# A change to a kernel

A Trainium2 kernel in raw Bass. Each change is traced through the code before it is run; then its result is given, and at the end why.

## The inputs

From the reference program:

~~~python
D_MODEL = 1024
BATCH = 1
SEQ = 512
DEPTH = 1
CHUNK = 64
EPS = 1e-6
A_HEADS = 8
A_KV_HEADS = 2
A_HEAD_DIM = 64
A_GROUP = A_HEADS // A_KV_HEADS
A_WINDOW = 128
A_WINDOW_CHUNKS = A_WINDOW // CHUNK
REL_BUCKETS = 32
REL_MAX_DIST = 128
B_HEADS = 4
B_KEY_DIM = 128
B_VAL_DIM = 128
B_CONV = 4
B_CONV_CH = 2 * B_HEADS * B_KEY_DIM + B_HEADS * B_VAL_DIM
MEM_LEN = 256
X_HEADS = 4
X_HEAD_DIM = 128
N_GROUPS = 4
EXPERTS_PER_GROUP = 8
N_EXPERTS = N_GROUPS * EXPERTS_PER_GROUP
TOP_K_IN_GROUP = 2
D_EXPERT = 256
IN_SIZES = (A_HEADS * A_HEAD_DIM, A_KV_HEADS * A_HEAD_DIM, A_KV_HEADS * A_HEAD_DIM,
            B_HEADS * B_KEY_DIM, B_HEADS * B_KEY_DIM, B_HEADS * B_VAL_DIM, B_HEADS * B_VAL_DIM,
            B_HEADS, B_HEADS, D_MODEL, D_MODEL)
IN_COLS = sum(IN_SIZES)
kernel_name = "hybrid_swa_gdn_hmoe_block"
~~~

The reference program's inputs, by name, type and shape:

~~~text
x: float32 [1, 512, 1024]
mem: float32 [1, 256, 1024]
rel_bias_table: float32 [32, 8]
norm_mix_g: float32 [1, 1024]
w_in: float32 [1, 1024, 4872]
a_sink: float32 [1, 8]
b_conv_w: float32 [1, 4, 1536]
b_A_log: float32 [1, 4]
b_dt_bias: float32 [1, 4]
b_norm_g: float32 [1, 128]
w_up_a: float32 [1, 512, 1024]
w_up_b: float32 [1, 512, 1024]
w_out: float32 [1, 1024, 1024]
norm_x_g: float32 [1, 1024]
norm_mem_g: float32 [1, 1024]
w_cq: float32 [1, 1024, 512]
w_ck: float32 [1, 1024, 512]
w_cv: float32 [1, 1024, 512]
w_co: float32 [1, 512, 1024]
norm_ffn_g: float32 [1, 1024]
w_group_router: float32 [1, 1024, 4]
b_group_router: float32 [1, 4]
w_expert_router: float32 [1, 1024, 32]
b_expert_router: float32 [1, 32]
w_exp_gate: float32 [1, 32, 1024, 256]
w_exp_up: float32 [1, 32, 1024, 256]
w_exp_down: float32 [1, 32, 256, 1024]
norm_final_g: float32 [1024]
~~~

## The kernel

This version passes the check below. Parts that the changes do not touch are left out, as marked.

~~~python
import itertools
from contextlib import ExitStack
import numpy as np
import concourse.bass as bass
from concourse import mybir
F32 = mybir.dt.float32
F32R = mybir.dt.float32r
I32 = mybir.dt.int32
ALU = mybir.AluOpType
ACT = mybir.ActivationFunctionType
AX = mybir.AxisListType.X
P = 128
T = 512
# ... lines 14 to 17 left out
A_HEADS, A_DIM, WIN = 8, 64, 64
A_KEYS = 3 * WIN
BIAS_W = 192
B_HEADS = 4
# ... lines 22 to 35 left out
BLOCK = 16
BANKS = 8
TURN = 32
# ... lines 39 to 49 left out
K_ID, K_INCL, K_STRICT, K_ONES, K_SEED, K_LEVEL = 0, 1, 2, 3, 4, 5
K_COLS = (K_LEVEL + 2) * P
K_BLOCK = K_COLS
# ... lines 53 to 61 left out
def constants():
# ... lines 63 to 68 left out
    for n, b in enumerate(LEVELS[:2]):
        blk = i // b
        m = ((blk[:, None] % 2 == 1) & (blk[None, :] == blk[:, None] - 1)).astype(np.float32)
        c[:, (K_LEVEL + n) * P:(K_LEVEL + n + 1) * P] = m
    column_of, row_of = 4 * (i[:, None] % 32 // 8) + i[None, :] // 32, i[None, :] % BLOCK
    c[:, K_SEED * P:(K_SEED + 1) * P] = column_of == row_of
    c[:, K_BLOCK:K_BLOCK + P // BLOCK] = i[:, None] // BLOCK == np.arange(P // BLOCK)
# ... lines 76 to 85 left out
    nf = np.maximum(n, 1).astype(np.float32)
    large = exact + (np.log(nf / exact).astype(np.float32) / np.float32(np.log(128 / exact)) * (nb - exact)).astype(np.int32)
    bucket = np.where(rel > 0, nb, 0) + np.where(n < exact, n, np.minimum(large, nb - 1))
    c[bucket, K_BUCKET + np.arange(BIAS_W - 1)] = 1.0
# ... lines 90 to 97 stand in the diff
        return 1
    return 2 if k in ("u", "S") else 0
def job_order():
    jobs = [("vec",)] + [("hT", "mix", t, q) for t in range(NT) for q in range(2)]
# ... lines 102 to 107 left out
            jobs.append(("ss", i // 10))
        if i in (7, 11):
            jobs.append(("st", i // 11))
    jobs += [("ab_k",), ("z", 1, 0), ("ab",), ("z", 1, 1), ("gcum",)]
# ... lines 112 to 118 stand in the diff
            for c in (a, b):
                out.append(("PX", c, n))
        for c in (a, b):
            out += [("ks", c), ("o1", c)] * (c > 0) + [("u", c)] + [("S", c)] * (c < NT - 1) + [("o2", c)]
        return out
    delta = chunk_pair(0, 1) + chunk_pair(2, 3)
    pieces = [("gp", f, kk) if kk < KD - 1 else ("ga", f) for f in range(8) for kk in range(KD)]
    for job in delta:
# ... lines 127 to 132 left out
    pt = [[("pt", t, g) for g in range(4 if t else 2)] for t in range(NT)]
    jobs += sc[0] + [("gb", 0)] + sc[1] + [("gb", 1), ("gb", 2)] + pt[0] + sc[2] + [("gb", 3), ("pv", 0)]
    jobs += pt[1] + sc[3] + [("gb", 4)] + [("ty", c) for c in range(NT)] + [("pv", 1)] + pt[2] + [("gb", 5), ("pv", 2), ("gb", 6), ("gb", 7)]
    jobs += pt[3] + [("hT", "mem", t, q) for t in range(NM) for q in range(2)] + [("pv", 3)]
# ... lines 137 to 140 left out
    turn = [[("hT", "x", t, q) for t in range(NT)] for q in range(2)]
    jobs += [("wp", 1, 0), ("wp", 1, 1), turn[0][0], ("wp", 1, 2), turn[0][1], ("wp", 1, 3), turn[0][2]]
    jobs += [("wo", 1, 0), turn[0][3], ("wo", 1, 1), turn[1][0], ("wo", 1, 2), turn[1][1], ("wo", 1, 3), turn[1][2]]
    jobs += [("ck", 0, 0), turn[1][3], ("ck", 0, 1), ("ck", 1, 0), ("cq", 0), ("cq", 1), ("ck", 1, 1)] + [("xs", t, 0) for t in range(NT)]
    jobs += [("cq", 2), ("xp", 0, 0), ("xp", 1, 0), ("cq", 3), ("xw", 0), ("xw", 1)]
    jobs += [("xs", 0, 1), ("xs", 1, 1), ("xp", 2, 0), ("xp", 3, 0), ("xs", 2, 1), ("xw", 2), ("xw", 3), ("xp", 0, 1), ("xp", 1, 1), ("xv", 0)]
    jobs += [("xs", 3, 1), ("xp", 2, 1), ("xv", 1), ("co", 0, 0), ("xv", 2), ("co", 1, 0), ("xp", 3, 1), ("co", 0, 1), ("xv", 3)]
    turn = [[("hT", "ffn", t, q) for q in range(2)] for t in range(NT)]
    jobs += [turn[0][0], ("co", 1, 1), turn[0][1], turn[1][0], ("co", 2, 0), turn[1][1], ("rt", 0), ("co", 2, 1), ("rt", 1), ("pos", 0)]
    jobs += turn[2] + [("co", 3, 0), ("pos", 1), ("rt", 2), ("hT", "ffn", 3, 0), ("co", 3, 1), ("ra", 3), ("kr", 0), ("hT", "ffn", 3, 1), ("pos", 2), ("kr", 1), ("rt", 3)]
    jobs += [("g0", 0), ("g0", 1), ("pos", 3), ("g0", 2), ("g0", 3), ("ls",), ("gt",), ("most",)]
    return jobs
PARTIAL = ("gp", "wp", "g0", "ra", "xw")
# ... lines 154 to 160 stand in the diff
def split(job):
    return job[0] in ("conv", "z", "ak", "aq", "gp", "ga", "gb", "ua", "ub", "wp", "wo", "cq", "co")
def low_in_place(c):
    return c[0] in ("ua", "ub") or c == ("wo", 0) or (c[0] == "w_in" and (c[1] < C_BQ or c[1] >= C_GA))
def emptied_by(job):
    if job == ("g0", NT - 1):
        return "act"
    if job[0] in PARTIAL or job[0] == "kr":
        return None
    if job in COPIED_BY_DVE:
        return "dve"
    return "act" if job[0] in ON_ACT or job[:2] == ("hT", "ffn") else "dve"
def chunks_of(job):
# ... lines 174 to 178 left out
    if k == "aq":
        return [("w_in", C_AQ + 128 * (job[1] // 2))]
    if k in ("ak", "av"):
        return [("w_in", C_AK)]
    if k in ("gp", "ga"):
        return [("w_in", C_GA + 256 * (job[1] // 2))]
    if k == "gb":
# ... lines 186 to 199 left out
def program(nc, x, mem, rel_bias_table, norm_mix_g, w_in, a_sink, b_conv_w, b_A_log, b_dt_bias, b_norm_g,
# ... lines 201 to 204 left out
    at = {job: n for n, job in enumerate(jobs)}
    nth = {}
    for who in ("act", "dve"):
        for n, job in enumerate(j for j in jobs if emptied_by(j) == who):
# ... lines 209 to 212 left out
    for job in jobs:
# ... lines 214 to 218 left out
    for job in jobs:
# ... lines 220 to 225 left out
    for job in jobs:
# ... lines 227 to 234 left out
    for n, job in enumerate((("kk", 0), ("PX", 0, 1), ("kk", 2), ("PX", 2, 1))):
# ... lines 236 to 243 left out
    for n, job in enumerate(jobs):
        gates, routes = at["G", 0] <= n <= at["ga", 7], n >= at["ra", LAST_TILE]
        if job[0] in ("gp", "ga"):
# ... lines 247 to 253 left out
        elif job[0] in LATE_BANKS:
# ... lines 255 to 258 left out
        if job[0] in ("wp", "xw", "ra"):
            unfinished.add(bank_index[job])
        elif job[0] in ("wo", "xv") or job == ("rt", LAST_TILE):
# ... lines 262 to 268 left out
    with ExitStack() as ctx:
        def sb(name, shape, dt=F32):
            return ctx.enter_context(nc.sbuf_tensor(name, shape, dt))
        def sem(name):
            return ctx.enter_context(nc.semaphore(name))
        bank = ctx.enter_context(nc.psum_tensor("bank", [P, BANKS, 512], F32))
        xres = sb("xres", [P, NT, D])
# ... lines 276 to 286 left out
        rt = sb("rt", [P, 1280])
# ... lines 288 to 304 left out
        qkv = cut(12 * T, "p (i t) -> p i t", i=12)
        gate_a = cut(8 * T, "p (i t) -> p i t", i=8)
        gate_b = qkv[:, 0:8, :]
        zs = cut(NT * T, "p (i h d) -> p i h d", i=NT, h=B_HEADS)
        aqT = cut(4 * T, "p (i t) -> p i t", i=4)
        yaT = aqT
        ybT = qkv[:, 8:12, :]
        akT = cut(T)
        av = cut(NT * P, "p (i t) -> p i t", i=NT)
        bias = rows[:, :, :].rearrange("p t d -> p (t d)")[:, 0:A_HEADS * A_KEYS].rearrange("p (h k) -> p h k", h=A_HEADS)
        o_flat = cut(2 * T)
        o_sb = [o_flat[:, T * c:T * c + T].rearrange("p (h l) -> p h l", h=B_HEADS) for c in range(2)]
# ... lines 317 to 319 left out
        work = {}
        work["a"] = cut(2 * T, "p (b h l) -> p b h l", b=2, h=B_HEADS)
        u_sb = cut(T, "p (h l) -> p h l", h=B_HEADS)
        state = cut(T, "p (h l) -> p h l", h=B_HEADS)
        xres_flat = xres[:, :, :].rearrange("p t d -> p (t d)")
        mem_rows = hT[:, 0:4, :].rearrange("p (m k) t -> p m (k t)", m=NM)
        for home, names in ((xres_flat, ("x", "at", "e", "bgk")),
                            (hT[:, :, :].rearrange("p k t -> p (k t)"), ("xt", "bv", "kd", "aqk"))):
            cut = cutter(home, KD * T)
            for name in names:
                work[name] = cut(2 * T, "p (b h l) -> p b h l", b=2, h=B_HEADS)
        work["p"] = work["e"]
# ... lines 332 to 337 stand in the diff
        diag = gate_a[:, 7, :].rearrange("p (t l) -> p t l", t=NT)
        conv_y, conv_th = gate_a[:, 0:2, :], gate_a[:, 2:4, :]
        conv_sq = [gate_a[:, 4, :], gate_a[:, 5, :]] + [aqT[:, n, :] for n in range(4)]
        ss_rows = [akT, av[:, :, :].rearrange("p i t -> p (i t)")]
        memT = arena[:, 10240:12288].rearrange("p (k m) -> p k m", k=KD)
# ... lines 343 to 359 left out
        gated = rt[:, 0:P]
        hid = gated
        gate_th = gated
        hidT = rt[:, P:2 * P]
# ... lines 364 to 369 left out
        a_log, dt_b = cut(B_HEADS), cut(B_HEADS)
# ... lines 371 to 376 left out
        (sp_m, sp_n, g_tok, beta, g_cum, g_last, gam, e_last, e_kd, s_bk, s_bgk, s_kd, s_bv, s_q) = th16
# ... lines 378 to 391 left out
        before = cut(160, "p (t e) -> p t e", t=NT + 1)
# ... lines 393 to 412 left out
        def const(k):
            return cst[:, k * P:(k + 1) * P]
        ident = const(K_ID)
        def over_heads(m):
            return m.rearrange("p (o l) -> p o l", o=1).to_broadcast([P, B_HEADS, P])
        def per_head(s, c, n=P):
            return s[:, 4 * c:4 * c + 4].rearrange("p (h o) -> p h o", o=1).to_broadcast([P, B_HEADS, n])
# ... lines 420 to 439 left out
        cleared = sem("cleared")
# ... lines 441 to 444 left out
        zth_ready, z_ready, zs_ready = sem("zth_ready"), sem("z_ready"), sem("zs_ready")
        ab_ready, ab_exp = sem("ab_ready"), sem("ab_exp")
        g_ready = sem("g_ready")
        cum_ready, cum_exp = sem("cum_ready"), sem("cum_exp")
# ... lines 449 to 455 stand in the diff
        sub_ready, p_exp, sum_ready, prob_ready = sem("sub_ready"), sem("p_exp"), sem("sum_ready"), sem("prob_ready")
        xmax_ready, xprob_ready = sem("xmax_ready"), sem("xprob_ready")
        merged_ready = sem("merged_ready")
        res_ready = sem("res_ready")
# ... lines 460 to 478 left out
        zero_out = sem("zero_out")
        own_made, own_turned, own_token_ready, own_summed = sem("own_made"), sem("own_turned"), sem("own_token_ready"), sem("own_summed")
        root_ready = sem("root_ready")
        step = {k: sem("step_" + k) for k in ("act", "dve", "pool")}
        def steps(eng, own):
# ... lines 484 to 487 left out
            def mark(ins, s=own):
                ins.then_inc(s, 1)
                count(s)
            def after(ins, s=own):
                ins.then_inc(s, 1)
                eng.wait_ge(s, count(s))
            def tell(s):
                eng.sem_inc(s, 1)
                count(s)
            return after, mark, tell, counted
        def job_done(eng, job):
            eng.wait_ge(done, at[job] + 1)
        def job_empty(eng, job):
            eng.wait_ge(emptied[emptied_by(job)], nth[job])
# ... lines 502 to 529 left out
        def half_bank(o, n):
            return o[:, 0:B_HEADS * P // 2].rearrange("p (h m b) -> p h m b", h=B_HEADS, b=LEVELS[n])
# ... lines 532 to 541 left out
        HALF = P // 2
# ... lines 543 to 584 left out
        def chunk_source(c, lo):
            kind, c0 = c
# ... lines 587 to 605 left out
        def _(sp):
# ... lines 607 to 613 left out
            for n, c in enumerate(chunks):
# ... lines 615 to 619 left out
                for v, j in itertools.product(range(2), range(2)) if interleaved(c) else []:
                    dst = chunk(c).rearrange("p (k j v c) -> p k j v c", j=2, v=2, c=HALF)[:, :, j, v, :]
                    src = w_in[0, :, c[1] + 256 * v + HALF * j:c[1] + 256 * v + HALF * j + HALF].rearrange("(k p) c -> p k c", p=P)
                    sp.dma_start(dst, src).then_inc(chunk_in[n % RING], 16)
                for lo in (0, HALF) if not interleaved(c) else []:
                    dst, src = chunk(c)[lo:lo + HALF, :].rearrange("p (k c) -> p k c", k=4 if c[0] in ("ua", "ub", "wo", "co") else 8), chunk_source(c, lo)
                    if n == 0:
                        dst, src = dst[:, 4:KD], src[:, 4:KD]
                    sp.dma_start(dst, src).then_inc(chunk_in[n % RING], 16)
                if n == RING - 1:
                    for dst, src in small:
                        sp.dma_start(dst, src).then_inc(small_in, 16)
                if n == RING + 1:
                    for dst, src in late:
                        sp.dma_start(dst, src).then_inc(late_in, 16)
# ... lines 635 to 680 left out
            with sp.If(most > CAP):
                sp.wait_ge(down_done, EXPERTS)
                sp.wait_ge(listed, 16 * 2 * NT)
                for r, e, n in rounds(sp):
                    sp.wait_ge(more_pe, n * 4 + 1)
                    for lo in (0, CAP):
                        sp.dma_start(y_all[lo:lo + CAP, :], slot_dest.rearrange("(s e) o -> s (e o)", e=EXPERTS)[bass.ds(r * CAP, CAP), :]).then_inc(more_idx_in, 16)
# ... lines 688 to 690 left out
            sp.dma_start(gain_out, norm_final_g.rearrange("(o d) -> o d", o=1).to_broadcast([P, D])).then_inc(gains_in, 16)
# ... lines 692 to 702 left out
        def _(pool):
# ... lines 704 to 726 left out
            for n in range(4):
                s = slice(n * CHUNK_W // 4, (n + 1) * CHUNK_W // 4)
                pool.wait_ge((lead_hi, w_hi)[n // 2], 1)
                after(pool.tensor_tensor(w_low[:, 0, s], lead[:, s], w_high[:, 0, s].bitcast(F32), ALU.subtract), w_lo if n == 3 else step["pool"])
            for t in range(NT):
                low_of_hT("mix", t)
            job_done(pool, ("hT", "mix", NT - 1, 1))
            for job in jobs:
# ... lines 735 to 750 left out
                for c in {("conv", 1): (0, 1), ("z", 1, 0): (0,), ("z", 1, 1): (1,)}.get(job, ()):
# ... lines 752 to 754 left out
                    gains = gain_b.rearrange("p (o l) -> p o l", o=1).to_broadcast([P, 2, P])
                    for t in range(2):
                        after(pool.tensor_tensor(z[:, t], z[:, t], gains, ALU.mult), zs_ready if t else step["pool"])
                if job == ("aq", 0):
                    job_done(pool, ("ak",))
                    after(pool.memset(pt_prev[0:HALF, :, :], 0.0), cleared)
                if k == "G":
# ... lines 762 to 768 stand in the diff
                if k == "xs":
                    _, t, hp = job
                    pool.wait_ge(xmax_ready, xsum_count[job])
                    pr, over = prob[t][:, 2 * hp:2 * hp + 2], xstat[:, 16 * t + 12 + 2 * hp:16 * t + 14 + 2 * hp]
                    after(pool.tensor_tensor(pr, pr, over.rearrange("p (h o) -> p h o", o=1).to_broadcast([P, 2, MEM]), ALU.mult), xprob_ready)
# ... lines 774 to 789 left out
                if k == "rt" and c == 0:
                    after(pool.memset(before[:, 0, :], 0.0))
                if k == "rt" and c != LAST_TILE - 1:
                    totals(c)
                if k == "rt" and c < NT - 1:
# ... lines 795 to 804 left out
            def column(table, rows_of, i, b):
                e = i * UNROLL + b
                return table[rows_of, e:e + 1] if isinstance(i, int) else table[rows_of, bass.ds(e, 1)]
            def gather(i, b):
                if not isinstance(i, int) or i * UNROLL + b >= DEEP:
                    pool.wait_ge(turned, i * UNROLL + (b + 1 - DEEP))
                pool.tensor_copy(idx[b][0:CAP, :], column(idx_all, slice(0, CAP), i, b)).then_inc(idx_set, 1)
# ... lines 812 to 821 left out
            def put(i, b):
                e1 = i * UNROLL + (b + 1)
                pool.tensor_copy(y_idx[b], column(y_all, slice(0, P), i, b)).then_inc(put_set, 1)
# ... lines 825 to 828 left out
            pool.wait_ge(zero_out, 16)
# ... lines 830 to 846 left out
            with pool.If(most > CAP):
# ... lines 848 to 852 left out
                for r, e, n in rounds(pool):
# ... lines 854 to 864 left out
                    pool.tensor_tensor(idx[0][0:CAP, :], y_idx[1][0:CAP, :], idx[1][0:CAP, :], ALU.subtract).then_inc(more_idx, 1)
# ... lines 866 to 874 left out
            for n in range(2):
                own, two = slice(14 + 2 * n, 16 + 2 * n), slice(2 * n, 2 * n + 2)
# ... lines 877 to 885 left out
        def _(pe):
# ... lines 887 to 908 left out
            def emit(job):
                k, o = job[0], bank_of(job)
                oh4 = o.rearrange("p (h l) -> p h l", h=4)
# ... lines 912 to 969 left out
                if job == ("z", 0, 0):
                    pe.wait_ge(w_hi, 1)
                    for t in range(2):
                        to, tok = o[:, 256 * t:256 * t + 256], slice(t * P, (t + 1) * P)
# ... lines 974 to 1001 left out
                if k == "sc":
                    _, t, g = job
                    if t == 0 and g == 0:
                        for need in (("aq", 3), ("ak",)):
                            job_empty(pe, need)
                    n = A_KEYS if t else P
                    first = t * P - WIN if t else 0
                    for i in range(2):
                        j = 2 * g + i
                        for v in range(2):
                            to = bank_of(("sc", t, g + 2 * v))
                            ins = sums(to[:, i * n:(i + 1) * n], [(aqT[HALF * v:HALF * v + HALF, j, t * P:(t + 1) * P],
                                                                  akT[HALF * v:HALF * v + HALF, first:first + n])])
# ... lines 1015 to 1017 left out
                if k == "pt":
                    _, t, g = job
                    pe.wait_ge(prob_ready, t + 1)
                    s, own = scores_of(t), WIN if t else 0
                    for i in range(4):
                        h = 4 * (g % 2) + i
                        if g < 2:
                            ins = pe.transpose(oh4[:, i], s[:, h, own:own + P], ident)
                        else:
                            ins = sums(oh4[HALF:P, i], [(s[:, h, 0:WIN], ident)])
                    return ins
                if k == "pv":
                    t = job[1]
                    job_empty(pe, ("pt", t, 3 if t else 1))
                    job_empty(pe, ("av",))
                    if t == 1:
                        pe.wait_ge(cleared, 4)
                    parts = [(t, pt_own)] + [(t - 1, pt_prev)] * (t > 0)
                    for n, (tile, probs) in enumerate(parts):
                        for v in range(2):
# ... lines 1038 to 1050 stand in the diff
                    for s, v in waits.get(k, []):
                        pe.wait_ge(s, v)
# ... lines 1053 to 1059 stand in the diff
                    if k == "PX":
                        job_empty(pe, ("P", c, job[2]))
                    if k in ("P", "PX") and LEVELS[job[2]] == HALF:
                        for h in range(B_HEADS):
                            if k == "P":
                                ins = sums(half_bank(o, job[2])[HALF:P, h], [(w["at"][0:HALF, h, HALF:P], w["x"][0:HALF, h, 0:HALF])])
                            else:
                                ins = sums(half_bank(o, job[2])[0:HALF, h], [(w["p"][HALF:P, h, 0:HALF], w["xt"][HALF:P, h, HALF:P])])
                        return ins
                    if k == "u" and c:
                        job_empty(pe, ("ks", c))
                    if k in ("o2", "S"):
                        job_empty(pe, ("u", c))
                    for h in range(B_HEADS):
                        pairs = {
                            "G": lambda: [(g_tok[:, 4 * c + h:4 * c + h + 1].to_broadcast([P, P]), const(K_INCL))],
                            "kk": lambda: [(qkv[:, 4 + h, tok], qkv[:, 4 + h, tok])],
                            "qk": lambda: [(qkv[:, 4 + h, tok], qkv[:, h, tok])],
                            "ks": lambda: [(qkv[:, 4 + h, tok], state[:, h])],
                            "P": lambda: [(w["at"][:, h], w["x"][:, h])],
                            "PX": lambda: [(w["p"][:, h], columns(w["xt"], job[2], True)[:, h])],
                            "u": lambda: [(w["xt"][:, h], w["bv"][:, h])],
                            "o1": lambda: [(qkv[:, h, tok], state[:, h])],
# ... lines 1083 to 1089 stand in the diff
                        else:
                            ins = sums(half_bank(o, job[2])[:, h] if k == "PX" else oh4[:, h], pairs[k]())
                    return ins
                if k in ("ua", "ub"):
                    f = job[1]
# ... lines 1095 to 1105 left out
                if k == "ck":
                    job_empty(pe, ("hT", "mem", NM - 1, 1))
                    i = job[2]
                    return sums(o[:, 0:MEM], [(wide(c0)[:, kk, P * i:P * i + P], memT[:, kk, :]) for kk in range(KD)])
                if k == "cv":
                    job_empty(pe, ("hT", "mem", NM - 1, 1))
# ... lines 1112 to 1114 left out
                if k == "cq":
# ... lines 1116 to 1120 left out
                if k == "xs":
# ... lines 1122 to 1210 left out
            def turn(b, s):
# ... lines 1212 to 1235 left out
            def expert(i, b, turn_next, turn_last=False):
# ... lines 1237 to 1243 left out
                pe.transpose(hidT_bank, hid, ident).then_inc(hidT_done, 1)
# ... lines 1245 to 1272 left out
            with pe.If(most > CAP):
                pe.sem_inc(more_pe, 1)
                pe.wait_ge(y_sb, EXPERTS + 2)
                for r, e, n in rounds(pe):
# ... lines 1277 to 1282 left out
                    pe.transpose(hidT_bank, hid, ident).then_inc(more_pe, 1)
# ... lines 1284 to 1303 left out
        def _(act):
            after, _, tell, _ = steps(act, step["act"])
            def copy(o, i, s, scale=1.0):
                after(nc.scalar.activation(o, i, ACT.Copy, scale=scale), s)
            for dst, src in first:
                act.dma_start(dst, src).then_inc(first_in, 16)
# ... lines 1310 to 1320 left out
            def norm_rows(phase, tiles, source):
                base = NORM_TILES[phase]
                for t in range(tiles):
                    dst = rows[:, t % 2, :] if phase != "mem" else o_flat
# ... lines 1325 to 1344 left out
            for n, job in enumerate(jobs):
                k, o = job[0], bank_of(job)
                oh4 = o.rearrange("p (h l) -> p h l", h=4)
# ... lines 1348 to 1359 left out
                if k == "bias":
                    act.wait_ge(biasf_ready, 1)
                    act.dma_start(bias_rows, bias_f[0:A_HEADS, :].rearrange("p (o c) -> p o c", o=1).to_broadcast([A_HEADS, WIN, BIAS_W])).then_inc(bias_out, 16)
                if job == ("conv", 8):
                    act.wait_ge(bias_out, 16)
                    act.wait_ge(cleared, 2)
                    for lo in (0, WIN):
                        src = bass.AP(tensor=bias_rows.tensor, offset=bias_rows.offset + WIN - 1,
                                      ap=[[BIAS_W - 1, WIN], [WIN * BIAS_W, A_HEADS], [1, 2 * WIN]])
                        act.dma_start(bias[lo:lo + WIN, :, lo:lo + 2 * WIN], src).then_inc(bias_in, 16)
                if job == ("conv", 9):
                    act.wait_ge(cleared, 3)
                    none = xres[:, NT - 1, :].rearrange("p (o d) -> p o d", o=1).to_broadcast([P, 8, D])
                    act.dma_start(y_half.rearrange("(p r h) c -> p r (h c)", r=8, h=2), none).then_inc(zero_out, 16)
# ... lines 1374 to 1399 left out
                if k == "aq":
                    copy(aqT[:, c, :], o, e)
                if k == "ak":
                    copy(akT, o, e)
                if k == "av":
                    copy(av[:, :, :], oh4, e)
                if k in ("ga", "gb"):
                    if k == "ga" and c == 0:
                        act.wait_ge(silu_ready, 12)
                        job_done(act, ("ss", 1))
                    after(nc.scalar.activation((gate_a if k == "ga" else gate_b)[:, c, :], o, ACT.Tanh, scale=0.5), e)
# ... lines 1411 to 1418 left out
                if k == "pt":
                    g = c
                    if g < 2:
                        copy(pt_own[:, 4 * g:4 * g + 4, :], oh4, e)
                    else:
                        copy(pt_prev[HALF:P, 4 * (g - 2):4 * (g - 2) + 4, :], oh4[HALF:P], e)
                if k == "pv":
                    copy(yaT[:, :, c * P:(c + 1) * P], oh4, e)
# ... lines 1427 to 1441 stand in the diff
                        n = 4 * c + h
                        copy(work["kd"][:, c % 2, h], oh4[:, h], kside_ready if h == 3 else step["act"], scale=s_kd[:, n:n + 1])
                    tell(e)
                if k == "tv":
                    for h in range(B_HEADS):
# ... lines 1447 to 1452 stand in the diff
                    copy(ybT[:, :, c * P:(c + 1) * P], oh4, e)
                if job in (("gb", 6), ("cv", 0)):
                    n, y, need = (0, yaT, ("pv", NT - 1)) if k == "cv" else (1, ybT, ("ty", NT - 1))
                    job_empty(act, need)
                    if n == 0:
                        job_done(act, ("hT", "mem", NM - 1, 1))
                    copy(y_hi[:, 4 * n:4 * n + 4, :], y, h_hi_ready["y"])
                if k == "ua":
                    act.wait_ge(merged_ready, c + 1)
                    copy(h_hi[:, c, :], gate_a[:, c, :], h_hi_ready["m"])
                if job == ("gb", 5):
# ... lines 1464 to 1472 left out
                if k == "cq":
                    copy(cqT[:, c, :], o, e, scale=float(P) ** -0.5)
                if k == "xs":
# ... lines 1476 to 1480 left out
                    for i in range(2):
                        h, so = 2 * hp + i, 16 * t
                        n = NORM_TILES["x"] + t
                        ins = nc.scalar.activation(prob[t][:, h, :], o[:, MEM * i:MEM * i + MEM], ACT.Exp, bias=xstat[:, so + 4 + h:so + 5 + h],
                                                   scale=rstd[:, n:n + 1], accum_out=xstat[:, so + 8 + h:so + 9 + h])
# ... lines 1486 to 1522 left out
            def act_experts(i, count):
                for b in range(count):
                    e1, y = i * UNROLL + b + 1, b % DEEP
                    act.wait_ge(gu_done, e1)
                    nc.scalar.activation(gate_th, bank[:, 1, 0:P], ACT.Tanh, scale=0.5).then_inc(gth_ready, 1)
# ... lines 1528 to 1542 left out
            with act.If(most > CAP):
# ... lines 1544 to 1546 left out
                for r, e, n in rounds(act):
                    act.wait_ge(more_pe, n * 4 + 3)
                    nc.scalar.activation(gate_th, bank[:, 1, 0:P], ACT.Tanh, scale=0.5).then_inc(more_gth, 1)
# ... lines 1550 to 1559 left out
        def _(dve):
            after, mark, tell, counted = steps(dve, step["dve"])
            tt, ts, stt = nc.vector.tensor_tensor, nc.vector.tensor_scalar, nc.vector.scalar_tensor_tensor
# ... lines 1563 to 1576 left out
            for t, count in ((0, 1), (1, 1), (2, 2)):
# ... lines 1578 to 1580 left out
                for tile in range(t, t + count):
                    after(ts(diag[:, tile], ident, rstd[:, tile:tile + 1], None, ALU.mult), diag_ready)
            gain_slots = gain_e.rearrange("p (k o) -> p k o", o=1).to_broadcast([P, KD, CAP])
            first_gain_slots = gcol["ffn"].rearrange("p (k o) -> p k o", o=1).to_broadcast([P, KD, CAP])
# ... lines 1585 to 1589 left out
            def silu(i):
                dve.wait_ge(th_ready, i + 1)
                after(stt(out=qkv[:, i, :], in0=conv_th[:, i % 2, :], scalar=1.0, in1=conv_y[:, i % 2, :], op0=ALU.add, op1=ALU.mult), silu_ready)
            def low_of_hT(phase, t):
                dve.wait_ge(h_hi_ready[phase], 2 * t + 1)
                s = (slice(0, P), slice(0, 4), slice(t * P, (t + 1) * P))
                after(tt(h_lo[s], hT[s], h_hi[s].bitcast(F32), ALU.subtract), h_lo_ready[phase])
                if phase == "x" and t >= X_POOL:
                    dve.wait_ge(h_hi_ready[phase], 2 * t + 2)
                    s = (slice(0, P), slice(4, KD), slice(t * P, (t + 1) * P))
                    after(tt(h_lo[s], hT[s], h_hi[s].bitcast(F32), ALU.subtract), h_lo_ready[phase])
            def choose_experts(c):
# ... lines 1602 to 1605 left out
                after(ts(oh[0][:, c, :], iota, sel_e[:, c, 0:1], None, ALU.is_equal))
                after(stt(out=oh[2][:, c, :], in0=iota, scalar=sel_e[:, c, 1:2], in1=oh[0][:, c, :], op0=ALU.is_equal, op1=ALU.add), oh_ready)
                after(ts(oh[1][:, c, :], iota, sel_e[:, c, 1:2], None, ALU.is_equal), oh_ready)
            def invert_blocks(pair):
                after(nc.vector.tensor_copy(solved.rearrange("p k u r -> p (k u r)"), const(K_SEED)))
# ... lines 1611 to 1620 stand in the diff
                by_system = inverse.rearrange("p (s q k) -> p k q s", s=2 * B_HEADS, q=4)
                after(nc.vector.transpose(by_system, solved.rearrange("p k u r -> p (k u r)")))
                per_chunk = inverse.rearrange("p (b h o m) -> p b h o m", b=2, h=B_HEADS, o=1)
                own = cst[:, K_BLOCK:K_BLOCK + P // BLOCK].rearrange("p (o i n) -> p o i n", o=1, n=1).to_broadcast([P, B_HEADS, P // BLOCK, BLOCK])
                for b in range(2):
                    blocks = work["x"][:, b].rearrange("p h (i m) -> p h i m", m=BLOCK)
                    after(tt(blocks, per_chunk[:, b].to_broadcast([P, B_HEADS, P // BLOCK, BLOCK]), own, ALU.mult), x0_ready)
                for b in range(2):
                    after(nc.vector.transpose(work["xt"][:, b].rearrange("p h l -> p (h l)"), work["x"][:, b].rearrange("p h l -> p (h l)")))
            for job in jobs:
                k, o, c = job[0], bank_of(job), job[-1]
                oh4 = o.rearrange("p (h l) -> p h l", h=4)
# ... lines 1633 to 1638 left out
                if job == ("gb", 1):
                    job_empty(dve, ("o2", NT - 1))
# ... lines 1641 to 1646 left out
                if job in (("gb", 1), ("gb", 3)):
                    for ch, h in itertools.product((0, 1) if job[1] == 1 else (2, 3), range(B_HEADS)):
                        n = 4 * ch + h
                        ins = stt(out=zs[:, ch, h], in0=o_sb[ch][:, h], scalar=o_scale[:, n:n + 1], in1=zs[:, ch, h], op0=ALU.mult, op1=ALU.mult)
                        mark(ins) if h < 3 else after(ins, y_ready)
                if mine and k != "rt":
# ... lines 1653 to 1659 left out
                if k == "hT" and mine:
                    _, phase, t, q = job
                    dst = (memT if phase == "mem" else hT)[:, 4 * q:4 * q + 4, t * P:(t + 1) * P]
# ... lines 1663 to 1711 left out
                if k == "gcum":
# ... lines 1713 to 1723 left out
                    after(tt(s_bk, beta, rk16, ALU.mult))
                    after(tt(s_bgk, s_bk, gam, ALU.mult))
                    after(tt(s_kd, rk16, e_kd, ALU.mult))
                    after(ts(s_bv, beta, 0.5, None, ALU.mult), coef_ready)
                if k == "sc":
# ... lines 1729 to 1734 left out
                    after(stt(out=s[:, h0:h0 + 2, :], in0=o[:, 0:2 * n].rearrange("p (h k) -> p h k", h=2), scalar=float(A_DIM) ** -0.5,
                             in1=bias[:, h0:h0 + 2, b0:b0 + n], op0=ALU.mult, op1=ALU.add), e)
                    if g == 3:
# ... lines 1738 to 1742 left out
                        after(tt(stat[:, 0:8], sink, stat[:, 0:8], ALU.subtract), sub_ready)
                if k == "G":
                    b = c % 2
                    dve.wait_ge(coef_ready, 1)
                    for h in range(B_HEADS):
                        ins = ts(work["e"][:, b, h], oh4[:, h], g_cum[:, 4 * c + h:4 * c + h + 1], 0.0, ALU.subtract, ALU.min)
# ... lines 1749 to 1755 stand in the diff
                        mark(ins) if h < 3 else after(ins, ap_ready if k == "kk" else aqk_ready)
# ... lines 1757 to 1774 stand in the diff
                    else:
                        w = columns(xt, job[2], True)
                        after(tt(w, w, half_bank(o, job[2]), ALU.subtract))
                        if width < TURN:
                            after(nc.vector.transpose(x.rearrange("p h l -> p (h l)"), xt.rearrange("p h l -> p (h l)")), e)
                        else:
                            for lo in (0, HALF):
                                even, odd = slice(lo, lo + TURN), slice(lo + TURN, lo + HALF)
                                after(nc.vector.transpose(x[odd, :, even], xt[even, :, odd]), e if lo else step["dve"])
                if k == "ks":
                    dve.wait_ge(v_ready, c + 1)
                    for h in range(B_HEADS):
                        v = work["bv"][:, c % 2, h]
                        ins = stt(out=v, in0=oh4[:, h], scalar=s_bgk[:, 4 * c + h:4 * c + h + 1], in1=v, op0=ALU.mult, op1=ALU.subtract)
                        mark(ins) if h < 3 else after(ins, e)
                if k == "o1":
                    if c == 2:
                        dve.wait_ge(zero_out, 16)
                    after(tt(o_sb[c], oh4, per_head(gam, c), ALU.mult), o1_ready)
                    tell(e)
                if k == "o2":
                    job_done(dve, job)
                    if c == 0:
                        after(nc.vector.tensor_copy(o_sb[0], oh4), o_raw)
                    else:
                        after(tt(o_sb[c], o_sb[c], oh4, ALU.add), o_raw)
                if k == "S":
                    if c == 0:
                        after(nc.vector.tensor_copy(state[:, :, :], oh4), state_ready)
                    else:
                        after(tt(state[:, :, :], state[:, :, :], per_head(e_last, c), ALU.mult))
                        after(tt(state[:, :, :], state[:, :, :], oh4, ALU.add), state_ready)
# ... lines 1807 to 1818 left out
                if k == "wo":
# ... lines 1820 to 1822 left out
                    xs = xres[:, t, 512 * n:512 * n + 512]
# ... lines 1824 to 1854 left out
                if k == "co":
                    _, t, n = job
                    xs = xres[:, t, 512 * n:512 * n + 512]
# ... lines 1858 to 1921 left out
            def dve_experts(i, count):
                for b in range(count):
# ... lines 1924 to 1930 left out
                    nc.vector.scalar_tensor_tensor(out=gated, in0=gate_th, scalar=1.0, in1=bank[:, 1, 0:P], op0=ALU.add, op1=ALU.mult).then_inc(step["dve"], 1)
                    dve.wait_ge(step["dve"], e1 + counted[step["dve"].name])
# ... lines 1933 to 1993 left out
~~~

## The check

Each version is built for the chip and then run in the instruction-level simulator with its race detector on. The run must end, and the outputs must be finite and agree with the reference within bounds. A version can fail by a data race, a semaphore race, a deadlock, NaN or inf, wrong values, a read of memory that it has not written, or a refusal by the build. The simulator fills memory that was never written with NaN and refuses most reads of bytes that still belong to an earlier tile.

## Change 1, to the kernel above

~~~diff
--- before.py
+++ after.py
@@ -90,8 +90,8 @@
     return c, dest.astype(np.int32), np.full((P, SLOTS // P), PAD_DEST, np.int32)
 def pieces_after(job):
     k = job[0]
-    if k in ("kk", "tv") and job[1] % 2:
-        return 3 if k == "kk" else 14
+    if k == "tv" and job[1] % 2:
+        return 18
     if k in ("P", "PX") and job[1] % 2:
         return 1
     if k == "o1":
@@ -112,7 +112,7 @@
     jobs += [("ak",), ("av",)] + [("aq", j) for j in range(4)]
     def chunk_pair(a, b):
         out = []
-        for kind in ("G", "kk", "tA", "qk", "tk", "tAT", "tv"):
+        for kind in ("G", "kk", "qk", "tk", "tv"):
             out += [(kind, a), (kind, b)]
         for n in range(len(LEVELS)):
             out += [("P", a, n), ("P", b, n)]
@@ -154,7 +154,7 @@
 LATE_BANKS = {"g0": 0, "gt": 0, "ls": 3, "most": 4, "kr": 6}
 EXP_AT = {("sc", 0, 3): 0, ("sc", 1, 3): 1, ("sc", 3, 0): 2, ("pt", 2, 3): 3}
 SOFTMAX_AT = {("gb", 1): 0, ("sc", 2, 0): 1, ("sc", 3, 0): 2, ("gb", 5): 3}
-ON_ACT = {"o2", "tAT", "tk", "tv", "u", "ty", "ga", "gb", "pt", "pv", "aq", "ak", "av", "cq", "xs", "xp"}
+ON_ACT = {"o2", "tk", "tv", "u", "ty", "ga", "gb", "pt", "pv", "aq", "ak", "av", "cq", "xs", "xp"}
 COPIED_BY_DVE = (("xp", 2, 0), ("xp", 3, 0))
 LAST_TILE = NT - 1
 X_POOL = 2
@@ -332,6 +332,7 @@
         cut = cutter(rows[:, :, :].rearrange("p t d -> p (t d)"), 2 * D, A_HEADS * A_KEYS)
         diagonal, inverse, solved = cut(2 * TURN * B_HEADS), cut(P), cut(P, "p (k u r) -> p k u r", k=4, u=2)
         product = inverse.rearrange("p (k u r) -> p k u r", k=4, u=2)
+        scaled_mask, system_scale = [work["a"], work["bgk"]], rt[:, 960:992]
         turned_rows = hT[:, :, :].rearrange("p k t -> p (k t)")[:, 0:2 * (32 * BLOCK + BLOCK)]
         o_sb += [work["bgk"][:, b] for b in range(2)]
         ab_part = gate_a[:, 6, :]
@@ -449,7 +450,7 @@
         coef_ready = sem("coef_ready")
         diff_ready, dec_exp, dec_ready = sem("diff_ready"), sem("dec_exp"), sem("dec_ready")
         ap_ready = sem("ap_ready")
-        a_ready = sem("a_ready")
+        mask_ready = sem("mask_ready")
         diagonal_ready, x0_ready = sem("diagonal_ready"), sem("x0_ready")
         aqk_ready, kside_ready, v_ready = sem("aqk_ready"), sem("kside_ready"), sem("v_ready")
         o1_ready, o_raw, y_ready, state_ready = sem("o1_ready"), sem("o_raw"), sem("y_ready"), sem("state_ready")
@@ -762,7 +763,7 @@
                     b = c % 2
                     pool.wait_ge(dec_exp, c + 1)
                     if c >= 2:
-                        job_done(pool, ("tAT", c - 2))
+                        job_empty(pool, ("P", c - 2, 0))
                     after(pool.tensor_tensor(work["a"][:, b], work["e"][:, b], over_heads(const(K_STRICT)), ALU.mult), dec_ready)
                     for own in range(2) if b else ():
                         after(pool.tensor_tensor(work["e"][:, own], work["e"][:, own], over_heads(const(K_INCL)), ALU.mult), dec_ready)
@@ -1038,13 +1039,13 @@
                             ins = pe.matmul(o[HALF * v:HALF * v + HALF, :], av[:, tile, HALF * v:HALF * v + HALF], probs[:, 4 * v:4 * v + 4, :],
                                             start=(n == 0), stop=(n == len(parts) - 1))
                     return ins
-                if k in ("G", "kk", "qk", "tA", "tk", "tAT", "tv", "ks", "u", "o1", "o2", "S", "ty", "P", "PX"):
+                if k in ("G", "kk", "qk", "tk", "tv", "ks", "u", "o1", "o2", "S", "ty", "P", "PX"):
                     c, b = job[1], job[1] % 2
                     tok = slice(c * P, (c + 1) * P)
                     w = {n: v[:, b] for n, v in work.items()}
                     waits = {
                         "kk": [(silu_ready, 12)], "qk": [(silu_ready, 12)], "tk": [(silu_ready, 12)], "tv": [(silu_ready, 12)],
-                        "tA": [(ap_ready, c + 1)], "tAT": [(a_ready, c + 1)], "ks": [(state_ready, c)],
+                        "ks": [(state_ready, c)],
                         "o2": [(aqk_ready, c + 1)], "ty": [(y_ready, c + 1)],
                         "u": [(v_ready, c + 1)], "S": [(kside_ready, c + 1)],
                     }
@@ -1053,7 +1054,6 @@
                     if k == "u":
                         job_empty(pe, ("PX", c, len(LEVELS) - 1))
                     if k == "P" and job[2] == 0:
-                        job_empty(pe, ("tAT", c))
                         pe.wait_ge(x0_ready, c + 1)
                     if k == "P" and job[2] > 0:
                         job_empty(pe, ("PX", c, job[2] - 1))
@@ -1083,7 +1083,7 @@
                             "o2": lambda: [(w["aqk"][:, h], u_sb[:, h])],
                             "S": lambda: [(w["kd"][:, h], u_sb[:, h])],
                         }
-                        turn = {"tA": lambda: w["x"][:, h], "tAT": lambda: w["a"][:, h], "tk": lambda: qkv[:, 4 + h, tok],
+                        turn = {"tk": lambda: qkv[:, 4 + h, tok],
                                 "tv": lambda: qkv[:, 8 + h, tok], "ty": lambda: zs[:, c, h]}
                         if k in turn:
                             ins = pe.transpose(oh4[:, h], turn[k](), ident)
@@ -1427,15 +1427,13 @@
                 if k == "G":
                     act.wait_ge(diff_ready, c + 1)
                     after(nc.scalar.activation(work["e"][:, c % 2], work["e"][:, c % 2], ACT.Exp), dec_exp)
-                if k == "tA":
-                    act.wait_ge(a_ready, c + 1)
+                if k == "kk":
+                    act.wait_ge(ap_ready, c + 1)
                     b = c % 2
                     by_column = diagonal.rearrange("p (m s) -> p s m", s=2 * B_HEADS)[:, B_HEADS * b:B_HEADS * b + B_HEADS]
                     for lo in range(0, P, TURN):
                         own = slice(lo, lo + TURN)
-                        copy(by_column[own], work["a"][own, b, :, own], diagonal_ready if lo == P - TURN else step["act"])
-                if k == "tAT":
-                    copy(work["at"][:, c % 2], oh4, e)
+                        copy(by_column[own], work["at"][own, b, :, own], diagonal_ready if lo == P - TURN else step["act"])
                 if k == "tk":
                     act.wait_ge(coef_ready, 1)
                     for h in range(B_HEADS):
@@ -1447,6 +1445,13 @@
                         n = 4 * c + h
                         copy(work["bv"][:, c % 2, h], oh4[:, h], v_ready if h == 3 else step["act"], scale=s_bv[:, n:n + 1])
                     tell(e)
+                    for level in range(2) if c % 2 else ():
+                        for own in (c - 1, c):
+                            if c > 1:
+                                job_empty(act, ("P", own - 2, level))
+                            for h in range(B_HEADS):
+                                n = 4 * own + h
+                                copy(scaled_mask[level][:, own % 2, h], const(K_LEVEL + level), mask_ready if h == 3 else step["act"], scale=s_bk[:, n:n + 1])
                 if k == "u":
                     copy(u_sb[:, :, :], oh4, e, scale=-1.0 if c else 1.0)
                 if k == "ty":
@@ -1611,10 +1616,15 @@
                 dve.wait_ge(diagonal_ready, 2 * pair + 2)
                 four_times = diagonal.rearrange("p (m o s) -> p m o s", o=1, s=2 * B_HEADS).to_broadcast([P, 2 * BLOCK, 4, 2 * B_HEADS])
                 after(nc.vector.transpose(turned_rows[:, 0:4 * 256], four_times))
+                scales = s_bk[:, 8 * pair:8 * pair + 8].rearrange("p (o s) -> p o s", o=1).to_broadcast([P, 4, 2 * B_HEADS])
+                after(nc.vector.transpose(system_scale, scales))
+                in_systems = turned_rows.rearrange("p (u c) -> p u c", u=2)[:, :, 0:TURN * BLOCK].rearrange("p u (j i) -> p u j i", i=TURN)[:, :, :, 0:BLOCK]
+                by_row_scale = system_scale.rearrange("p (u j o) -> p u j o", u=2, o=1).to_broadcast([P, 2, BLOCK, BLOCK])
+                after(tt(in_systems, in_systems, by_row_scale, ALU.mult))
                 own_block = turned_rows.rearrange("p (o u c) -> p o u c", o=1, u=2)
                 for j in range(BLOCK - 1):
                     n = BLOCK - 1 - j
-                    column = own_block[:, :, :, 33 * j + 1:33 * j + 1 + n].to_broadcast([P, 4, 2, n])
+                    column = own_block[:, :, :, 33 * j + TURN:33 * j + TURN * n + 1:TURN].to_broadcast([P, 4, 2, n])
                     below, under = product[:, :, :, j + 1:BLOCK], solved[:, :, :, j + 1:BLOCK]
                     after(tt(below, column, solved[:, :, :, j:j + 1].to_broadcast([P, 4, 2, n]), ALU.mult))
                     after(tt(under, under, below, ALU.subtract))
@@ -1749,7 +1759,7 @@
                         mark(ins) if h < 3 else after(ins, diff_ready)
                     tell(e)
                 if k in ("kk", "qk"):
-                    b, dst, dec = c % 2, *(("x", "a") if k == "kk" else ("aqk", "e"))
+                    b, dst, dec = c % 2, *(("at", "a") if k == "kk" else ("aqk", "e"))
                     dve.wait_ge(dec_ready, 4 * (c // 2) + b + (1 if k == "kk" else 3))
                     for h in range(B_HEADS):
                         ins = stt(out=work[dst][:, b, h], in0=oh4[:, h], scalar=rk16[:, 4 * c + h:4 * c + h + 1], in1=work[dec][:, b, h], op0=ALU.mult, op1=ALU.mult)
@@ -1757,18 +1767,14 @@
                     tell(e)
                     if k == "qk" and b:
                         invert_blocks(c // 2)
-                if k == "tA":
-                    for h in range(B_HEADS):
-                        ins = stt(out=work["a"][:, c % 2, h], in0=oh4[:, h], scalar=s_bk[:, 4 * c + h:4 * c + h + 1], in1=ident, op0=ALU.mult, op1=ALU.subtract)
-                        mark(ins) if h < 3 else after(ins, a_ready)
-                    tell(e)
                 if k in ("P", "PX"):
                     b, width = job[1] % 2, LEVELS[job[2]]
                     x, xt = work["x"][:, b], work["xt"][:, b]
                     if k == "P" and width == HALF:
-                        after(nc.vector.tensor_copy(work["p"][HALF:P, b, :, 0:HALF], half_bank(o, job[2])[HALF:P, :, 0]), e)
+                        after(tt(work["p"][HALF:P, b, :, 0:HALF], half_bank(o, job[2])[HALF:P, :, 0], per_head(s_bk, job[1], HALF)[HALF:P], ALU.mult), e)
                     elif k == "P":
-                        after(tt(work["p"][:, b], oh4, over_heads(const(K_LEVEL + job[2])), ALU.mult), e)
+                        dve.wait_ge(mask_ready, 4 * (job[1] // 2) + 2 * job[2] + b + 1)
+                        after(tt(work["p"][:, b], oh4, scaled_mask[job[2]][:, b], ALU.mult), e)
                     elif width == HALF:
                         w = columns(xt, job[2], True)[0:HALF]
                         after(tt(w, w, half_bank(o, job[2])[0:HALF], ALU.subtract), e)
~~~

### Trace

1. The diff, in order.
   - `pieces_after`: 18 pieces after an odd `tv`, none after an odd `kk`.
   - `chunk_pair` and `ON_ACT`: `tA` and `tAT` go.
   - Buffers: `scaled_mask` is `work["a"]` and `work["bgk"]`; `system_scale` is `rt[:, 960:992]`.
   - `a_ready` becomes `mask_ready`.
   - Pool `G`: it waits for `("P", c-2, 0)` to be emptied.
   - PE: the `tA` and `tAT` waits and operands go.
   - ACT: the diagonal copy moves to `kk` and reads `at`; new mask copies follow an odd `tv`.
   - DVE: `invert_blocks` scales rows and uses a stepped column; `kk` writes `at`; `P` applies the scale through the mask or `s_bk`.

2. Piece counts. Odd chunks are 1 and 3, so the old sum was 2*(3+14) = 34 and the new one is 2*18 = 36, out of 8*8 = 64 gate pieces. The loop that deals out the pieces and the bank assignment are left out.

3. Does the stepped column pick the right elements? `kk` now leaves `at` with the source token on partitions and the target on the free axis. `diagonal` holds (m, s) with m the target, so after the 32x32 transpose element (target i, source j) lies at 32i+j. Column j below the diagonal starts at 32(j+1)+j = 33j+32 with step 32. For j=0, n=15 it runs 32..480 (slice end 481); for j=7, n=8 it runs 263..487; for j=14, n=1 it is 494 alone. The second block sits at 33*16 = 528, and `turned_rows` has 2*528 = 1056 columns. The addresses are right.

4. Is the row scale on the right axis? `scales` is [P,4,8], 32 columns. Its transpose puts s_bk of row 32q+r for system s in column r, with r = 16u+target. `by_row_scale` is [P,2,16,16], broadcast over sources, and `in_systems` is [P,2,16,16] with strides 528, 32, 1. Shapes agree and all operands are in SBUF. Each DVE step goes through `after`, which orders transpose, scale and elimination. `system_scale` is written before its read; the other tenants of `rt` near column 960 are left out.

5. Values in `P`. The product has the target on partitions. For levels 0 and 1 the mask copy scales by `s_bk[:, n:n+1]`, n = 4*own+h, per target partition. At width 64, `per_head(s_bk, job[1], HALF)[HALF:P]` is [64,4,64], matching the half bank. The lost `-ident` lay only on the diagonal, which the level masks exclude. The algebra holds.

6. `at` and `diagonal` lifetimes. DVE writes `at` for chunk 2 only after emptying `P` of chunk 0, whose matmuls were its readers on PE. ACT reads `at` after `act.wait_ge(ap_ready, c + 1)`. For chunk 2, `ap_ready` 3 comes after DVE's pair-0 `invert_blocks`, so the old `diagonal` has been read. PE's first `P` waits `x0_ready`, downstream of those DVE writes and of `diagonal_ready`. Removing the `tAT` wait opens nothing there.

7. `mask_ready`. ACT raises it once per (level, own): pair 0 gives 1,2,3,4 and pair 1 gives 5..8. DVE waits 4*(c//2)+2*level+b+1: chunk 0 level 0 gives 1, chunk 1 level 1 gives 4, chunk 2 level 0 gives 5, chunk 3 level 1 gives 8. They match. ACT's `job_empty(act, ("P", own - 2, level))` names jobs of pair 0, all earlier in the order, so no cycle appears.

8. Mask 0 in `work["a"]`. DVE's `kk` reads the decay there; ACT has waited for both chunks' `ap_ready` before `tv` of the odd chunk. Pool overwrites half b at `G` c=2 or 3 only after DVE emptied `("P", c-2, 0)`. Those reads and writes are ordered.

9. Mask 1 in `work["bgk"]`: what else uses these bytes? The tuple `("x", "at", "e", "bgk")` is cut from `xres_flat`, 2*T = 1024 columns each. So `bgk` is columns 3072..4095. `xres` is [P, NT, D] with NT=4, D=1024, so `bgk` is exactly `xres[:, NT - 1, :]`.

10. Who reads that region? At `("conv", 9)` ACT runs `none = xres[:, NT - 1, :]...to_broadcast([P, 8, D])`, then `act.dma_start(y_half..., none).then_inc(zero_out, 16)`. This DMA moves 128*8*1024*4 bytes = 4 MiB of zeros out of those columns. Issue on ACT's queue does not mean the read is finished: the Trainium skill's DMA page says the DMA runs on the SDMA engines and only the full completion count shows it done.

11. Is there a wait before the new write? At `("tv", 1)`, level 1, own 0, `c > 1` is false, so no `job_empty` runs; `copy(scaled_mask[1][:, 0, h], ...)` then writes columns 3072.. onward. The `after` waits concern its own copies. Earlier ACT waits printed here are `dec_exp` through itself, `diff_ready`, `ap_ready` and `coef_ready`; none carries `zero_out`. The printed `zero_out` waits are DVE's at `o1` with `c == 2` and Pool's before the experts, both later than `tv` 1. DVE's wait was the guard for the first former write of `bgk`, through `o_sb[2]`. The new writer comes a pair earlier on another engine without it.

12. Could an omitted line close it? Some ACT lines before this job are left out, but the printed path of `tv` has no such wait. The DMA read and ACT write of the same bytes are unordered; if the write wins, scaled masks go into `y_half` instead of zeros.

13. Later use of `bgk`: pair-1 mask 1 is read by DVE in `P`, before DVE's own `o1` of chunk 2 writes `o_sb[2]`. That order holds on one engine with `after` waits.

14. Ranking: the algebra, counts and the `work["a"]` reuse close. The remaining fault is ACT's write of `work["bgk"]` at `("tv", 1)` against the outstanding zeroing DMA. The race detector should report it before any value comparison. The forecast is a data race, with the left-out ACT lines the only doubt.

Verdict before the run: it fails with a data race (chance of passing: 12 in 100).

### Result

The version failed with a data race.

~~~text
RaceCondition: Single-core race (core 0)
WRITE(xres) without proper synchronization with prior op READ(xres) that updates zero_out to 16, but this WRITE only waited on zero_out >= 0. The prior op is SDMA packets on HWDGE queue of Activation (qActDynamicHW) engines 0,1,2,3,4,5,6,7,8,9,10,11,12,13,14,15 (#9 on engine 0).
Prior Instruction I-6522 : ACT DMACopy wait:S[cleared]>=3 out=[dt.float32@y_half_set:[[1024, 1024], [1, 1], [1, 1024]]] in=[dt.float32@xres_set+3072:[[4096, 128], [0, 8], [1, 1024]]] queue=qActDynamicHW mode=Copy oob_is_err=True cce_op=AluOpType.bypass single_packet=False ant_dge_precooked=False  update:S[zero_out]+=16
Current Instruction I-6678 : ACT Activation wait:S[mask_ready]>=2 out=[dt.float32@xres_set+3072:[[4096, 128], [1, 128]]] in=[dt.float32@cst_set+768:[[1740, 128], [1, 128]], 0, dt.float32@tiny_set+748:[[984, 128], [1, 1]], 0] func=ActivationFunctionType.Copy  update:S[step_act]++1
~~~

## Trying a fix

Steps 9 to 11 found it: I-6522 is the `conv` 9 DMA reading `xres_set+3072` and raising `zero_out` by 16. I-6678 is the level-1 mask copy at `("tv", 1)`, writing there with `zero_out >= 0`. ACT needs the full 16 before its first write of `work["bgk"]`.

~~~diff
--- before.py
+++ after.py
@@ -1447,4 +1447,6 @@
                     tell(e)
                     for level in range(2) if c % 2 else ():
+                        if level and c == 1:
+                            act.wait_ge(zero_out, 16)
                         for own in (c - 1, c):
                             if c > 1:
~~~

The wait precedes every mask-1 copy of pair 0, and the pair-1 copies follow on ACT. The DMA was issued at `conv` 9 and depends only on `cleared`, already waited for, so no cycle arises. Mask 0 has no such reader. The main risk is a fault this race hid: likely `rt[:, 960:992]` with left-out tenants, or bank and piece counts. The algebra and the `mask_ready` counts agree, so a pass is expected. Chance of passing: 84 in 100.

The patched version passed the check.

The pass confirms that the race is gone and that the likely risks in `rt[:, 960:992]` and in the bank and piece counts, which rest on left-out lines, did not show; the patched version was not run on a chip. The wait cures the fault and keeps the whole change. It gives up the overlap of the zeroing DMA with ACT's work from the first level-1 mask copy on. Moving the DMA's source off `work["bgk"]` would be another place to mend.

## Why change 1 failed

The deciding rule is on the Trainium skill's DMA page: only the full semaphore increment shows a DMA finished, so the fact that ACT issued the DMA does not order ACT's later activation write after the DMA's reads. Before the change the printed writers of these columns after the DMA were `o_sb[2]` and `o_sb[3]` on DVE, behind its own wait at `o1`. On a chip the DMA could send scaled masks into `y_half` instead of zeros; how often is not run.

The trace in hindsight. The forecast was right, and for the real cause: steps 9 to 11 decided it. Recounted and confirmed: 34 and 36 pieces, column starts 32, 263 and 494, 1056 columns in `turned_rows`, 4 MiB moved, and `mask_ready` targets 1, 4, 5 and 8. The mask source at +768 is 6*128, the second level mask.

Step 11's list of earlier ACT waits is incomplete: `biasf_ready`, `bias_out` and `cleared` are among those printed too, and none of them carries `zero_out`. Step 12 left open whether an omitted ACT line might wait for `zero_out`; the message settles that none does. Step 2 (piece dealing) and step 4 (other tenants of `rt`) rested partly on left-out lines; the patched version, which keeps both, passed.

To carry over. When a change gives a reused buffer a new or earlier writer, resolve the name to its columns in the home tensor and list every earlier access to them, DMAs included. A compute engine that becomes such a writer needs to be ordered after the completion of each of those DMAs (here by a wait for the full count) before its first write, even if it issued the DMA itself.
